# A change to a kernel

A Trainium2 kernel in raw Bass. Each change is traced through the code before it is run; then its result is given, and at the end why.

## The inputs

From the reference program:

~~~python
D_MODEL = 1024
BATCH = 1
SEQ = 256
DEPTH = 1
CHUNK = 64
Q_BLOCK = 128
EPS = 1e-6
FOX_HEADS = 4
FOX_DIM = 128
GDN_HEADS = 4
GDN_DK = 128
GDN_DV = 128
GDN_CONV = 4
SB_HEADS = 4
SB_DIM = 128
MEM_TOKENS = 256
MEM_HEADS = 4
MEM_DIM = 128
D_FF = 2816
FFN_CONV = 3
N_BRANCH = 3
FOX_W = FOX_HEADS * FOX_DIM
GDN_KW = GDN_HEADS * GDN_DK
GDN_VW = GDN_HEADS * GDN_DV
SB_W = SB_HEADS * SB_DIM
MEM_W = MEM_HEADS * MEM_DIM
IN_SPLITS = (
    FOX_W, FOX_W, FOX_W, FOX_HEADS,
    GDN_KW, GDN_KW, GDN_VW, GDN_HEADS, GDN_HEADS, GDN_VW,
    SB_W, SB_W, SB_W,
    N_BRANCH * D_MODEL,
)
N_IN = sum(IN_SPLITS)
D_MIX = D_MODEL
N_ATTN_HEADS = 8
ATTN_HEAD_DIM = 64
D_ATTN = N_ATTN_HEADS * ATTN_HEAD_DIM
D_POOL = D_MIX - D_ATTN
POOL_WINDOWS = (2, 4, 8, 16)
N_POOL_GROUPS = len(POOL_WINDOWS)
POOL_GROUP_DIM = D_POOL // N_POOL_GROUPS
D_IN = 3 * D_ATTN + D_POOL
MOBA_BLOCK = 256
MOBA_TOPK = 3
Q_CHUNK = 32
N_MEM = 256
XA_HEADS = 4
XA_HEAD_DIM = D_MODEL // XA_HEADS
def setup_inputs(seed=0):
    out = dict(first_inputs(seed))
    for name, value in second_inputs(seed + 1).items():
        if name != "x":
            out[name + "_2"] = value
    return out
def setup_inputs(seed=0):
    import zlib
    import numpy as np
    out = dict(_drawn_inputs(seed))
    spreads = {}
    factors = {'norm_mix': 3.277,
     'fox_qnorm': 8.0,
     'fox_knorm': 8.0,
     'gdn_onorm': 6.936,
     'gate_bias': 8.0,
     'norm_xq': 8.0,
     'norm_mem': 8.0,
     'mq_norm': 8.0,
     'mk_norm': 8.0,
     'norm_ffn': 12.602,
     'ffn_conv_b': 24.774,
     'ffn1_pre_g_2': 64.0,
     'ffn1_post_g_2': 64.0,
     'mix_pre_g_2': 48.081,
     'pool_scale_2': 56.432,
     'mix_post_g_2': 54.945,
     'xa_pre_g_2': 8.0,
     'mem_g_2': 6.633,
     'xa_post_g_2': 63.22,
     'ffn2_pre_g_2': 64.0,
     'ffn2_post_g_2': 64.0}
    for name, (base, spread) in spreads.items():
        noise = np.random.default_rng([zlib.crc32(name.encode()), seed]).standard_normal(out[name].shape)
        drawn = base * np.exp(spread * noise) if base else spread * noise
        out[name] = __import__('jax').numpy.asarray(drawn.astype(out[name].dtype))
    for name, factor in factors.items():
        out[name] = (out[name] * factor).astype(out[name].dtype)
    return out
~~~

## The kernel

This version passes the check below. Parts that the changes do not touch are left out, as marked.

~~~python
from contextlib import ExitStack
import numpy as np
import concourse.bass as bass
from concourse import mybir
F32 = mybir.dt.float32
F32R = mybir.dt.float32r
ALU = mybir.AluOpType
ACT = mybir.ActivationFunctionType
AX_X = mybir.AxisListType.X
P = 128
T = 256
NT = T // P
D = 1024
KD = D // P
HD = 128
NH = 4
DFF = 2816
KF = DFF // P
EPS = 1e-6
NEG = -1e30
# ... lines 21 to 26 stand in the diff
GA = GB + 4
GZ = GA + 4
SQ = GZ + 512
SK, SV = SQ + 512, SQ + 1024
GATES = SQ + 3 * 512
def param_columns():
    col, n = {}, 0
    for name, rows in [("norm_mix", 8), ("norm_xq", 8), ("norm_mem", 8), ("norm_ffn", 8), ("ffn1_pre_g_2", 8),
                       ("mix_pre_g_2", 8), ("xa_pre_g_2", 8), ("mem_g_2", 8), ("ffn2_pre_g_2", 8),
                       ("gdn_conv", 48), ("fox_qnorm", 1), ("fox_knorm", 1), ("gdn_onorm", 1),
                       ("mq_norm", 1), ("mk_norm", 1)]:
        col[name] = n
        n += rows
    first = n
    n = 128
    for name, rows in [("ffn_conv", 3 * 2 * KF), ("ffn_conv_b", 2 * KF), ("gate_bias", 24), ("pool_scale_2", 4)]:
        col[name] = n
        n += rows
    return col, first, n
class Plan:
    def __init__(self):
        self.steps, self.number, self.engine = [], {}, {}
        self.count = {"pe": 0, "act": 0, "dve": 0, "pool": 0}
        self.chunks, self.bank_read, self.bank_wait, self.ready, self.fresh = [], {}, {}, {}, {}
    def add(self, engine, name, *args):
        self.count[engine] += 1
        self.steps.append((engine, name, args))
        self.number[(name, *args)] = self.count[engine]
        self.engine[name] = engine
    def take(self, user, banks, reader):
        self.bank_wait[user] = [r for r in dict.fromkeys(self.bank_read.get(b) for b in banks) if r]
        for b in banks:
            self.bank_read[b] = reader
def build_chunks(w):
# ... lines 61 to 63 left out
    def cols(name, c0, x, banks, evac, **k):
        out.append(dict(kind="A", srcs=[((0, 256), kpn(w[name][:, c0:c0 + 256]))], x=x, banks=banks, evac=evac, **k))
    def vals(name, c0, x, evac, **k):
        for half in range(2):
            out.append(dict(kind="V", half=half, srcs=[((0, 512), kpn(w[name][512 * half:512 * half + 512, c0:c0 + 512]))],
                            x=x, banks=(2, 3), evac=evac if half else None, **k))
    def rows(name, n, x, evac):
        for j in range(n):
            out.append(dict(kind="R", j=j, last=j == n - 1, srcs=[((0, 1024), kpn(w[name][256 * j:256 * j + 256, :]))],
                            x=x, banks=(4, 5, 6, 7), evac=evac if j == n - 1 else None, name=name))
    win = "w_in"
    turn = 0
    for i in range(6):
        cols(win, GQ + 256 * i, "x", (turn % 2,), "conv", i=i)
        turn += 1
    out.append(dict(kind="S", srcs=[((0, 8), kpn(w[win][:, GB:GB + 8])), ((8, 12), kpn(w[win][:, FF:FF + 4])),
                                    ((12, P), kpn(w[win][:, GZ:GZ + P - 12]))], x="x", banks=(0,), evac="rows"))
    turn += 1
    for what, c0 in (("fq", FQ), ("fk", FK)):
        for i in range(2):
            cols(win, c0 + 256 * i, "x", (turn % 2,), "copy", to=what, i=i)
            turn += 1
    vals(win, FV, "x", "vcopy", to="fv")
    for what, c0 in (("sq", SQ), ("sk", SK)):
        for i in range(2):
            cols(win, c0 + 256 * i, "x", (turn % 2,), "copy", to=what, i=i)
            turn += 1
    vals(win, SV, "x", "vcopy", to="sv")
    for i in range(2):
        cols(win, GZ + 256 * i, "x", (turn % 2,), "gz", i=i)
        turn += 1
# ... lines 95 to 101 stand in the diff
    rows("w_out", 4, "x", "resid")
    for i in range(2):
        cols("w_mkv", 256 * i, "m1", (i,), "copy", to="mk", i=i)
    for i in range(2):
        cols("w_mq", 256 * i, "x", (i,), "copy", to="mq", i=i)
    vals("w_mkv", 512, "m1", "vcopy", to="mv")
    def xa_k(i):
        cols("xa_wkv_2", 256 * i, "m2", (i % 2,), "copy", to="xk", i=i)
    def xa_v(i):
        vals("xa_wkv_2", 1024 + 512 * i, "m2", "vcopy", to="xv%d" % i)
    xa_k(0)
    xa_k(1)
    rows("w_mo", 2, "ym", "resid")
    xa_k(2)
    def ffn(f, gate, up, down, c_up):
        for i in range(KF // 2):
            b = 2 * ((KF // 2 - 1 - i) % 4)
            cols(gate, 256 * i, "x", (b,), None, f=f, i=i, part="gate")
            cols(up, c_up + 256 * i, "x", (b + 1,), "ffn", f=f, i=i, part="up")
        rows(down, KF // 2, "h%d" % f, "resid" if f == 0 else "post")
    ffn(0, "w_up", "w_up", "w_down", DFF)
    xa_k(3)
    ffn(1, "ffn1_w_gate_2", "ffn1_w_up_2", "ffn1_w_down_2", 0)
# ... lines 125 to 127 left out
    for n, i in enumerate((0, 2, 1, 3)):
# ... lines 129 to 136 left out
    ffn(2, "ffn2_w_gate_2", "ffn2_w_up_2", "ffn2_w_down_2", 0)
# ... lines 138 to 140 left out
def build_plan(chunks):
    pl = Plan()
    pl.chunks = chunks
    n = len(chunks)
    side, late = [], []
    ready = {f"y{br}": [("yl", br)] for br in range(3)}
    ready["ym"] = [("ol", "mem", 2), ("ol", "mem", 3)]
    def hook(k=1):
        for chain in list(side):
            for _ in range(k):
# ... lines 151 to 166 left out
    def mm(c, k=1):
        ch = chunks[c]
        if ch["x"][0] == "h":
            pl.ready[c] = [("fl", int(ch["x"][1]), ch["j"])]
        elif ch["x"] in ("x", "m1", "m2"):
# ... lines 172 to 174 left out
        else:
            pl.ready[c] = ready[ch["x"]]
        split(c + LEAD)
        ev = ch["evac"]
        end = {"conv": ("cv_add", c), "copy": ("copy", c), "vcopy": ("copy", c), "gz": ("copy", c), "gate": ("copy", c),
               "rows": ("rows0",), "gated": ("gated", c), "resid": ("resid", c), "post": ("post2", c)}
        if ch["kind"] in "AOS":
            if "f" in ch:
                reader = ("cd", ch["i"]) if ch["f"] == 0 else ("fm" if ch["part"] == "up" else "fs", ch["f"], ch["i"])
            else:
                reader = end[ev]
            pl.take(("mm", c, 0), ch["banks"], reader)
        elif ch["kind"] == "V" and ch["half"] == 0:
            pl.take(("mm", c, 0), ch["banks"], ("copy", c + 1))
        elif ch["kind"] == "R" and ch["j"] == 0:
            e = c
            while not chunks[e]["last"]:
                e += 1
            pl.take(("mm", c, 0), ch["banks"], end[chunks[e]["evac"]][:1] + (e, 1))
# ... lines 194 to 199 stand in the diff
        if ev == "rows":
            pl.add("dve", "rows0")
        elif ev == "conv":
            pl.add("act", "cv_mul", c)
            pl.add("dve", "cv_add", c)
            late.append(("act", "cv_silu", c))
        elif ev in ("copy", "vcopy", "gz", "gate"):
            pl.add("act", "copy", c)
        elif ev == "gated":
            pl.add("dve", "gated", c)
        elif ev == "resid":
            for t in range(NT):
# ... lines 212 to 217 stand in the diff
            f, i = ch["f"], ch["i"]
            if f == 0:
                pl.add("act", "ca", i)
                pl.add("dve", "cd", i)
            rest = [("act", "fs", f, i), ("dve", "fm", f, i), ("act", "fh", f, i), ("dve", "fl", f, i)]
            if f == 0:
                late.extend(rest)
            else:
                for s in rest:
                    pl.add(*s)
        hook(k)
    def norm(name, into="x"):
        norm_scale(name)
        norm_turn(name, into)
    def norm_scale(name):
        for t in range(NT):
            pl.add("act", "ns", name, t)
        pl.add("act", "nr", name)
        for t in range(NT):
            pl.add("dve", "nd", name, t)
    def norm_turn(name, into):
        for j in range(4):
            pl.take(("nt", name, j), (j,), ("nl", name, j))
            pl.add("pe", "nt", name, j)
# ... lines 242 to 277 left out
    for _ in range(7):
        mm(c)
        c += 1
    pl.add("act", "tables", "rows")
# ... lines 282 to 292 left out
    for _ in range(4):
# ... lines 294 to 298 left out
    mm(c)
    mm(c + 1)
    c += 2
    for h in range(NH):
        b += attend("fox", h)
    if not any(chain is b for chain in side):
        side.append(b)
    for _ in range(6):
        mm(c)
        c += 1
    for h in range(NH):
        b += stick(h)
    if not any(chain is b for chain in side):
        side.append(b)
    for _ in range(2):
        mm(c)
        c += 1
    pl.add("act", "gzs")
    for _ in range(12):
        mm(c)
# ... lines 319 to 338 stand in the diff
        pl.add("dve", "mixl", q)
    ready["x"] = ("mixl",)
    pl.add("pool", "mem_load")
    mm(c)
    mm(c + 1)
    mm(c + 2)
    norm_scale("norm_mem")
    mm(c + 3)
    norm_turn("norm_mem", "m1")
    c += 4
    mm(c)
    mm(c + 1)
    c += 2
    norm("norm_xq")
    for j in ("mk0", "mk1"):
        side.append(hn(j))
    pl.add("pool", "mem2_load")
    for _ in range(2):
        mm(c)
        c += 1
    drain()
    side.append(hn("mq0") + hn("mq1"))
    mm(c)
    mm(c + 1)
    c += 2
    drain()
    norm("mem_g_2", "m2")
    for lane in range(2):
        side.append(attend("mem", lane) + attend("mem", lane + 2))
    mm(c)
    mm(c + 1)
    c += 2
    drain()
    mm(c)
    mm(c + 1)
    c += 2
    mm(c)
    c += 1
    norm("norm_ffn")
    pl.add("pool", "gain_load", 0)
# ... lines 379 to 392 stand in the diff
    pl.add("pool", "gain_load", 1)
    norm("mix_pre_g_2")
    pl.add("pool", "pool_tables")
    for _ in range(4):
        mm(c)
        c += 1
    for lane in range(2):
        side.append(sum((attend("moba", h) for h in range(lane, 8, 2)), []))
    for _ in range(4):
        mm(c)
        c += 1
    for g in range(4):
        pl.add("dve", "pl_win", g)
        hook()
    drain()
    for g in range(4):
        pl.add("pe", "pl_mm", g)
        pl.add("act", "pl_h", g)
        pl.add("dve", "pl_l", g)
    ready["y5"] = [("ol", "moba", 6), ("ol", "moba", 7), ("pl_l", 3)]
    for _ in range(4):
# ... lines 414 to 427 left out
    for _ in range(4):
# ... lines 429 to 432 left out
    for _ in range(KF + KF // 2):
# ... lines 434 to 437 left out
def two_blocks_kernel(nc, w, out):
    chunks = build_chunks(w)
    plan = build_plan(chunks)
    COL, n_first, n_cols = param_columns()
    with ExitStack() as fixed:
        def sb(name, shape, dt=F32, stack=fixed):
            return stack.enter_context(nc.sbuf_tensor(name, shape, dt))
# ... lines 445 to 447 left out
        x = sb("x_tok", [P, NT, D])
# ... lines 449 to 452 left out
        cmask = sb("cmask", [P, NT, T])
        pcol = sb("pcol", [P, 3 * P])
        small = sb("small", [P, 64])
        eps = small[:, 0:1]
        ms = small[:, 32:34]
        rn = small[:, 34:36]
        fbias, alog, dtb, ealog = (small[0:4, 36 + i:37 + i] for i in range(4))
        per_gate = small[0:4, 36:39]
        gsc = small[:, 40:41]
        nmx = [small[:, 42:44], small[:, 44:46]]
        rsm = [small[:, 46:48], small[:, 48:50]]
        rrc = [small[:, 50:52], small[:, 52:54]]
# ... lines 465 to 477 left out
        gcols = sb("gcols", [P, NT, 3, 4], stack=r1)
# ... lines 479 to 481 left out
        gates = sb("gates", [P, 24, T], stack=r1)
# ... lines 483 to 485 left out
        fv_ = sb("fv_", [P, NT, 512], stack=r1a)
        sv_ = sb("sv_", [P, NT, 512], stack=r1a)
# ... lines 488 to 499 left out
        for br in (2, 0, 1):
            ybh[br] = sb(f"ybh{br}", [P, NH, T], F32R, stack=r1b)
            ybl[br] = sb(f"ybl{br}", [P, NH, T], F32R, stack=r1b)
# ... lines 503 to 505 left out
        xs = sb("xs", [P, NT, D], stack=r2p)
        gain = sb("gain", [P, D], stack=r2p)
# ... lines 508 to 510 left out
        xv_ = sb("xv_", [P, NT, D], stack=r2p)
        r2 = ExitStack()
        memx = sb("memx", [P, NT, D], stack=r2)
# ... lines 514 to 516 left out
        mv_ = sb("mv_", [P, NT, 512], stack=r2)
# ... lines 518 to 533 left out
        bv_ = sb("bv_", [P, NT, 512], stack=r5)
# ... lines 535 to 543 left out
        banks = fixed.enter_context(nc.psum_tensor("banks", [P, 8, 512], F32))
        def bank(i):
            return banks[:, i, :]
        def sem(name):
            return fixed.enter_context(nc.semaphore(name))
        pe_done, act_done, dve_done, pool_done = (sem(s) for s in ("pe_done", "act_done", "dve_done", "pool_done"))
        DONE = {"pe": pe_done, "act": act_done, "dve": dve_done, "pool": pool_done}
        raw_in = [sem(f"raw_in{i}") for i in range(RING)]
        x_in, par_in, mem_in, mem2_in, gains_in, pw_in, out_done = (
            sem(s) for s in ("x_in", "par_in", "mem_in", "mem2_in", "gains_in", "pw_in", "out_done"))
        act_link, dve_link, pool_link = sem("act_link"), sem("dve_link"), sem("pool_link")
        def at(name, *args):
            return plan.number[(name, *args)]
        landed, used = [], [0] * RING
        for c, ch in enumerate(chunks):
# ... lines 559 to 561 left out
        LOG_EXP = "natural_log_exp_and_others"
        last = {ch["name"]: c for c, ch in enumerate(chunks) if ch["kind"] == "R"}
        LAST_ROWS = {"norm_xq": last["w_out"], "norm_ffn": last["w_mo"], "ffn1_pre_g_2": last["w_down"],
                     "mix_pre_g_2": last["ffn1_w_down_2"], "xa_pre_g_2": last["w_out_2"], "ffn2_pre_g_2": last["xa_wo_2"]}
        NORM_BEFORE = {"norm_xq": "norm_mem", "mem_g_2": "norm_xq", "norm_ffn": "mem_g_2", "ffn1_pre_g_2": "norm_ffn"}
        LAST_NORM = {last["ffn1_w_down_2"]: "ffn1_pre_g_2", last["w_out_2"]: "mix_pre_g_2", last["xa_wo_2"]: "xa_pre_g_2",
                     last["ffn2_w_down_2"]: "ffn2_pre_g_2"}
        POSTS = [c for c, ch in enumerate(chunks) if ch["evac"] == "post"]
        def width(ch):
            return {"A": 256, "S": 256, "V": 512, "O": 512, "R": 1024}[ch["kind"]]
        def chunk_of(to, i):
            return max(c for c, ch in enumerate(chunks)
                       if (ch.get("to") == to or ch["evac"] == to) and (i is None or ch.get("i") == i))
        def pair(f, i):
            cg, cu = (c for c, ch in enumerate(chunks) if ch.get("f") == f and ch.get("i") == i)
# ... lines 577 to 586 left out
        def gate_row(i):
            return gates[0:4, i, :]
        W2, E2, GBR, EBR = gates[0:4, 0:2, :], gates[0:4, 2:4, :], gate_row(4), gate_row(5)
        SP2, BETA, GLOG, TAIL, ETAIL, EGC, BEGC = gates[0:4, 6:8, :], *(gate_row(i) for i in range(8, 14))
        R12 = gates[0:12, 14, :]
        prow = gates[:, 0:3, 0:P]
        lev_tmp = [gates[:, 15, i * P:(i + 1) * P] for i in range(2)]
        xs1 = gates[:, 16:24, :].rearrange("p a b -> p (a b)").rearrange("p (t d) -> p t d", t=NT)
        XHL = {"x": (xh, xl), "m1": (mh, ml), "m2": (m2h, m2l), "ym": (y2h, y2l), "y5": (y5h, y5l),
               "h0": (hh, hl), "h1": (hh, hl), "h2": (hh, hl)}
        for br in range(3):
            XHL[f"y{br}"] = (ybh[br], ybl[br])
        NORM = {"norm_mix": (x, xh, xl), "norm_xq": (x, xh, xl), "norm_ffn": (x, xh, xl), "norm_mem": (memx, mh, ml),
# ... lines 600 to 638 left out
        def _(sp):
            sp.dma_start(x[:, :, :], w["x"].rearrange("(t p) d -> p t d", p=P)).then_inc(x_in, 16)
            sp.dma_start(prow, w["params"].rearrange("(j r) c -> r j c", r=P)).then_inc(par_in, 16)
            for c, ch in enumerate(chunks):
# ... lines 643 to 650 left out
            for t in range(NT):
                sp.wait_ge(dve_done, at("post2", len(chunks) - 1, t))
                sp.dma_start(out[t * P:(t + 1) * P, :], x[:, t, :]).then_inc(out_done, 16)
            sp.wait_ge(out_done, 16 * NT)
        @block.gpsimd
        def _(pool):
            linked = [0]
            def link(ins):
                linked[0] += 1
                ins.then_inc(pool_link, 1)
                pool.wait_ge(pool_link, linked[0])
# ... lines 662 to 664 left out
            def consts():
# ... lines 666 to 668 left out
                pool.memset(eps, EPS).then_inc(pool_done, 1)
            def consts2():
# ... lines 671 to 673 left out
                link(select(cmask[:, :, :], cmask[:, :, :], [[P, NT], [-1, T]], 0, 1, NEG))
# ... lines 675 to 703 left out
            def l_mask(t, l):
# ... lines 705 to 709 left out
                elif t:
                    pool.wait_ge(dve_done, at("r_s", 0, 1))
                pool.tensor_tensor(gMs[l % 2][:, :, :], gM[:, :, :], lev[:, l, :].unsqueeze(1).to_broadcast([P, NH, P]),
                                   ALU.mult).then_inc(pool_done, 1)
            def mem_load():
                pool.wait_ge(dve_done, at("mixl", 3))
                pool.dma_start(memx[:, :, :], w["mem"].rearrange("(t p) d -> p t d", p=P)).then_inc(mem_in, 16)
                pool.memset(small[:, 60:61], 0.0).then_inc(pool_done, 1)
            def gain_load(i):
                if i:
                    pool.wait_ge(dve_done, at("post2", POSTS[i - 1], 1))
# ... lines 721 to 723 left out
                pool.dma_start(gain[:, :], w[name].to_broadcast([P, D])).then_inc(gains_in, 16)
                pool.memset(small[:, 61:62], 0.0).then_inc(pool_done, 1)
            def mem2_load():
                pool.wait_ge(dve_done, at("nd", "norm_mem", 1))
                pool.dma_start(memx[:, :, :], w["mem_2"].rearrange("(t p) d -> p t d", p=P)).then_inc(mem2_in, 16)
                pool.memset(small[:, 62:63], 0.0).then_inc(pool_done, 1)
            def pool_tables():
                pool.wait_ge(dve_done, at("nl", "mix_pre_g_2", 3))
                pool.dma_start(poolw[:, :, :], w["pool_w_2"].rearrange("(g c) d -> c g d", c=P)).then_inc(pw_in, 16)
                link(pool.iota(dist[:, :, :], [[P, NT], [-1, T]], 0, 1, allow_small_or_imprecise_dtypes=True))
                link(select(dist[:, :, :], dist[:, :, :], [[P, NT], [-1, T]], 0, 1, -NEG))
# ... lines 735 to 741 left out
        def _(pe):
# ... lines 743 to 748 left out
            def mm(c, part):
                ch = chunks[c]
                slot, (Xh, Xl), b = c % RING, XHL[ch["x"]], ch["banks"]
# ... lines 752 to 759 left out
                if ch["kind"] in "SA":
# ... lines 761 to 766 left out
                    for k in ks:
                        if k % 2 == 0 and part == 0 and c in plan.fresh and plan.fresh[c]:
                            pe.wait_ge(dve_done, at(*plan.fresh[c], k // 2))
                        for i, (a, v) in enumerate(((wh, Xh), (wh, Xl), (wl, Xh))):
                            ins = pe.matmul(o, a[:, k, cols_], v[:, k, :],
                                            start=(k == 0 and i == 0), stop=(k == KD - 1 and i == 2))
                elif ch["kind"] == "O":
                    for m in range(2):
                        o = (2 * part + m) * P
                        for k in range(NH):
                            for i, (a, v) in enumerate(((wh, Xh), (wh, Xl), (wl, Xh))):
                                ins = pe.matmul(bank(b[part])[:, m * T:(m + 1) * T], a[:, k, o:o + P], v[:, k, :],
                                                start=(k == 0 and i == 0), stop=(k == NH - 1 and i == 2))
                elif ch["kind"] == "V":
                    for kk in range(2 * part, 2 * part + 2):
# ... lines 782 to 784 left out
                        for t in range(NT):
                            for i, (v, a) in enumerate(((Xh, wh), (Xh, wl), (Xl, wh))):
                                ins = pe.matmul(bank(b[t]), v[:, k, t * P:(t + 1) * P], a[:, kk, :],
                                                start=(k == 0 and i == 0), stop=(k == KD - 1 and i == 2))
                else:
# ... lines 790 to 792 left out
                    for t in range(NT):
                        for nb in range(2):
                            for i, (v, a) in enumerate(((Xh, wh), (Xh, wl), (Xl, wh))):
# ... lines 796 to 798 left out
            def nt(name, j):
                src = xs1 if name == "norm_mix" else xs
                pe.wait_ge(dve_done, at("nd", name, 1))
                for step in plan.bank_wait[("nt", name, j)]:
                    pe.wait_ge(DONE[plan.engine[step[0]]], at(*step))
                for k in range(2):
                    for t in range(NT):
# ... lines 806 to 814 left out
            def rows6():
                pe.wait_ge(dve_done, at("rows5"))
                pe.wait_ge(dve_done, at("params_c"))
                for t in range(NT):
                    for j, row in enumerate((BETA, BEGC, ETAIL)):
# ... lines 820 to 822 left out
            def hn_sum(job):
                dst, sq, rr, b, *_ = HN[job]
# ... lines 825 to 829 left out
                elif job in HN_BEFORE:
# ... lines 831 to 919 left out
            def sc(kind, h):
                s_, pt_, b, *_ = lane(kind, h)
# ... lines 922 to 929 left out
                elif kind == "mem":
                    pe.wait_ge(dve_done, at("hn_mul", "mq1"))
                elif kind == "moba":
# ... lines 933 to 935 left out
                for t in range(NT):
# ... lines 937 to 942 left out
                    elif kind == "mem":
                        ins = pe.matmul(o, mq_[:, h, q], mk_[:, h, :], start=True, stop=True)
                    elif kind == "moba":
# ... lines 946 to 951 left out
            def pt(kind, h):
                s_, pt_, b0, b, *_ = lane(kind, h)
# ... lines 954 to 957 left out
                for kb in range(2):
                    for t in range(NT):
# ... lines 960 to 962 left out
            def pv(kind, h):
                s_, pt_, b, *_ = lane(kind, h)
# ... lines 965 to 1004 left out
        def _(act):
            linked = [0]
            def link(ins):
                linked[0] += 1
                ins.then_inc(act_link, 1)
                act.wait_ge(act_link, linked[0])
            nc.scalar.preload_act_table_set(LOG_EXP)
            def tables(phase):
                ins = nc.scalar.preload_act_table_set(LOG_EXP)
                act.activation(small[:, 59:60], eps, ACT.Copy).then_inc(act_done, 1)
            def hi(c):
# ... lines 1016 to 1018 left out
                act.activation(whi[c % RING][:, :], raw[c % RING][:, :], ACT.Copy).then_inc(act_done, 1)
            def ns(name, t):
                src, junk = NORM[name][0], (xs1 if name == "norm_mix" else xs)
                if name == "norm_mix":
                    act.wait_ge(x_in, 16)
                elif name == "norm_mem":
                    act.wait_ge(mem_in, 16)
                elif name == "mem_g_2":
# ... lines 1027 to 1029 left out
                elif name in LAST_ROWS:
                    act.wait_ge(dve_done, at("post2", LAST_ROWS[name], t))
                if name in NORM_BEFORE:
                    act.wait_ge(pe_done, at("nt", NORM_BEFORE[name], 3))
                act.activation(junk[:, t, :], src[:, t, :], ACT.Square, accum_out=ms[:, t:t + 1]).then_inc(act_done, 1)
            def nr(name):
                act.wait_ge(pool_done, at("consts"))
                link(act.activation(rn, ms, ACT.Ln, bias=eps, scale=1.0 / D))
                act.activation(rn, rn, ACT.Exp, scale=-0.5).then_inc(act_done, 1)
            def nh(name, j):
                act.wait_ge(pe_done, at("nt", name, j))
                act.wait_ge(dve_done, at("params_c"))
                gname = name
                for k in range(2):
                    kt = 2 * j + k
                    ins = act.activation(NORM[name][1][:, kt, :], bank(j)[:, k * T:(k + 1) * T], ACT.Copy, scale=pcolumn(gname, kt))
# ... lines 1046 to 1057 left out
            def cv_mul(c):
                i = chunks[c]["i"]
                act.wait_ge(pe_done, at("mm", c, 1))
                dst = (gq_, gk_, gv_)[i // 2]
                for m in range(2):
                    ins = act.activation(dst[:, 2 * (i % 2) + m, :], bank(chunks[c]["banks"][0])[:, m * T:(m + 1) * T], ACT.Copy,
                                         scale=pcolumn("gdn_conv", 3 * 12 + 2 * i + m))
                ins.then_inc(act_done, 1)
            def cv_silu(c):
                i = chunks[c]["i"]
# ... lines 1068 to 1070 left out
            def copy(c):
                ch = chunks[c]
                act.wait_ge(pe_done, at("mm", c, 1))
                if ch["kind"] == "V":
                    for t in range(NT):
                        ins = act.activation(TO[ch["to"]][:, t, :], bank(ch["banks"][t]), ACT.Copy)
                elif ch["evac"] == "copy":
                    ins = act.activation(TO[ch["to"]][:, 2 * ch["i"]:2 * ch["i"] + 2, :],
                                         bank(ch["banks"][0]).rearrange("p (a b) -> p a b", a=2), ACT.Copy)
                elif ch["evac"] == "gz":
                    ins = act.activation(gz_[:, 2 * ch["i"]:2 * ch["i"] + 2, :],
                                         bank(ch["banks"][0]).rearrange("p (a b) -> p a b", a=2), ACT.Copy)
                else:
                    if ch["i"] == 0:
                        act.wait_ge(dve_done, at("rows7"))
                        act.wait_ge(pool_done, at("consts2"))
                    for m in range(2):
                        f = 2 * ch["i"] + m
                        ins = act.activation(gates[:, f, :], bank(ch["banks"][0])[:, m * T:(m + 1) * T], ACT.Identity,
                                             bias=pcolumn("gate_bias", f))
                ins.then_inc(act_done, 1)
            def gzs():
# ... lines 1093 to 1104 stand in the diff
                    pass
                act.activation(mat(sq), dst, ACT.Square).then_inc(act_done, 1)
            def hn_r(job):
                dst, sq, rr, b, g, inv, f, gate = HN[job]
                act.wait_ge(pe_done, at("hn_sum", job))
                if job in HN_BEFORE:
                    act.wait_ge(dve_done, at("hn_mul", HN_BEFORE[job]))
                link(act.activation(flat(rr[:]), bank(b), ACT.Ln, bias=eps, scale=inv))
                act.activation(flat(rr[:]), flat(rr[:]), ACT.Exp, scale=-0.5).then_inc(act_done, 1)
            def g_exp(t):
                act.wait_ge(dve_done, at("g_mask", t))
                act.activation(gM[:, :, :], gM[:, :, :], ACT.Exp)
                act.activation(gAT[:, :, :], gAT[:, :, :], ACT.Exp).then_inc(act_done, 1)
            def g_kb(t):
                act.wait_ge(pe_done, at("g_turn", t))
                act.wait_ge(dve_done, at("rows7"))
                for h in range(NH):
                    act.activation(gKb[:, h, :], bank(4)[:, h * P:(h + 1) * P], ACT.Copy, scale=gcols[:, t, 1, h:h + 1])
                    ins = act.activation(gKt[:, h, :], bank(4)[:, h * P:(h + 1) * P], ACT.Copy, scale=gcols[:, t, 2, h:h + 1])
                ins.then_inc(act_done, 1)
            def l_uc(t, l):
                act.wait_ge(pe_done, at("l_u", t, l))
                act.activation(gU[:, :, :], per_head(bank(4)), ACT.Copy).then_inc(act_done, 1)
            def g_w(t):
                act.wait_ge(pe_done, at("g_uw", t))
                act.activation(gU[:, :, :], per_head(bank(5)), ACT.Copy).then_inc(act_done, 1)
# ... lines 1131 to 1133 left out
            def r_oc(t, j):
                act.wait_ge(pe_done, at("r_o", t, j))
                s = slice(t * P + j * CH, t * P + (j + 1) * CH)
                act.activation(gq_[:, :, s], bank(5)[:, 0:NH * CH].rearrange("p (h e) -> p h e", h=NH), ACT.Copy).then_inc(act_done, 1)
            def ex(kind, h):
# ... lines 1139 to 1144 left out
                for t in range(NT):
                    ins = act.activation(s_[:, t * T:(t + 1) * T], src[:, t * T:(t + 1) * T], ACT.Exp, bias=nm[:, t:t + 1],
                                         scale=f, accum_out=rs[:, t:t + 1])
                ins.then_inc(act_done, 1)
            def pc(kind, h):
                s_, pt_, b0, b, *_ = lane(kind, h)
# ... lines 1151 to 1153 left out
                act.activation(pt_[:, :], bank(b), ACT.Copy).then_inc(act_done, 1)
            def oc(kind, h):
                s_, pt_, b, *_ = lane(kind, h)
                act.wait_ge(pe_done, at("pv", kind, h))
                if kind == "fox":
                    ins = act.activation(fq_[:, h, :], bank(b)[:, 0:T], ACT.Copy)
                elif kind == "mem":
                    ins = act.activation(y2h[:, h, :], bank(b)[:, 0:T], ACT.Copy)
                elif kind == "moba":
                    r = slice(64 * (h % 2), 64 * (h % 2) + 64)
                    ins = act.activation(y5h[r, h // 2, :], bank(b)[r, 0:T], ACT.Copy)
                else:
                    ins = act.activation(y5h[:, 2 * h:2 * h + 2, :], bank(b).rearrange("p (a b) -> p a b", a=2), ACT.Copy)
                ins.then_inc(act_done, 1)
            def z_e(h):
# ... lines 1169 to 1175 left out
                act.activation(S1[:, 0:n], bank(6)[:, 0:n], ACT.Copy, scale=f)
# ... lines 1177 to 1182 left out
            def z_oc(h):
                act.wait_ge(pe_done, at("z_o", h))
                act.activation(sq_[:, h, :], bank(6)[:, 0:T], ACT.Copy).then_inc(act_done, 1)
            def yh(br):
                act.wait_ge(pe_done, at("z_o", NH - 1))
                act.wait_ge(dve_done, at("hn_mul", "fk1"))
                if br == 1:
                    act.wait_ge(dve_done, at("hn_mul", "go1"))
                act.activation(ybh[br][:, :, :], (fq_, gq_, sq_)[br][:, :, :], ACT.Copy).then_inc(act_done, 1)
            def mixh(q):
                act.wait_ge(dve_done, at("mix", q))
                act.activation(xh[:, 2 * q:2 * q + 2, :], gates[:, 2 * q:2 * q + 2, :], ACT.Copy).then_inc(act_done, 1)
            def ca(i):
                cg, cu = pair(0, i)
                act.wait_ge(pe_done, at("mm", cu, 1))
                if i >= 2:
                    act.wait_ge(dve_done, at("fm", 0, i - 2))
                for a, c in enumerate((cg, cu)):
                    for m in range(2):
                        f = a * KF + 2 * i + m
                        ins = act.activation(CA[i % 2][:, a, m * T:(m + 1) * T], bank(chunks[c]["banks"][0])[:, m * T:(m + 1) * T],
                                             ACT.Identity, scale=pcolumn("ffn_conv", 2 * 2 * KF + f), bias=pcolumn("ffn_conv_b", f))
                ins.then_inc(act_done, 1)
            def fs(f, i):
                cg, cu = pair(f, i)
                if i >= 2:
                    act.wait_ge(dve_done, at("fl", f, i - 2))
                if f == 0:
                    act.wait_ge(dve_done, at("cd", i))
                    ins = act.activation(SG[i % 2][:, :], CA[i % 2][:, 0, :], ACT.Silu)
                else:
                    act.wait_ge(pe_done, at("mm", cg, 1))
                    ins = act.activation(SG[i % 2][:, :], bank(chunks[cg]["banks"][0]), ACT.Silu)
                ins.then_inc(act_done, 1)
            def fh(f, i):
                act.wait_ge(dve_done, at("fm", f, i))
# ... lines 1219 to 1228 stand in the diff
                act.activation(rn, rn, ACT.Exp, scale=-0.5).then_inc(act_done, 1)
            def pl_h(g):
                act.wait_ge(pe_done, at("pl_mm", g))
                act.activation(y5h[:, 4 + g, :], bank(4 + g)[:, 0:T], ACT.Copy, scale=pcolumn("pool_scale_2", g)).then_inc(act_done, 1)
            run(act, "act", locals())
        @block.vector
        def _(dve):
            linked = [0]
            def link(ins):
                linked[0] += 1
                ins.then_inc(dve_link, 1)
                dve.wait_ge(dve_link, linked[0])
            def lo(c):
                dve.wait_ge(act_done, at("hi", c))
                dve.tensor_tensor(wlo[c % RING][:, :], raw[c % RING][:, :], whi[c % RING][:, :], ALU.subtract).then_inc(dve_done, 1)
            def params_c():
                dve.wait_ge(pe_done, at("params"))
                link(dve.tensor_copy(pcol[:, :], bank(4)[:, 0:3 * P]))
                dve.tensor_scalar(gsc, pcolumn("fox_qnorm"), float(HD) ** -0.5, None, ALU.mult).then_inc(dve_done, 1)
            def nd(name, t):
                dst = xs1 if name == "norm_mix" else xs
                dve.wait_ge(act_done, at("nr", name))
                dve.tensor_scalar(dst[:, t, :], NORM[name][0][:, t, :], rn[:, t:t + 1], None, ALU.mult).then_inc(dve_done, 1)
            def nl(name, j):
                dve.wait_ge(act_done, at("nh", name, j))
                _, h_, l_ = NORM[name]
                for k in range(2):
                    kt = 2 * j + k
                    ins = dve.scalar_tensor_tensor(l_[:, kt, :], bank(j)[:, k * T:(k + 1) * T], pcolumn(name, kt), h_[:, kt, :],
                                                   ALU.mult, ALU.subtract)
                ins.then_inc(dve_done, 1)
            def rows0():
                dve.wait_ge(pe_done, at("mm", chunk_of("rows", None), 1))
                dve.tensor_copy(R12, bank(chunks[chunk_of("rows", None)]["banks"][0])[0:12, 0:T]).then_inc(dve_done, 1)
            def rows1():
# ... lines 1264 to 1267 left out
                dve.tensor_scalar(W2[:, 0, :], bank(5)[0:4, 0:T], fbias, -1.0, ALU.add, ALU.mult).then_inc(dve_done, 1)
            def rows3():
# ... lines 1270 to 1273 left out
                dve.tensor_scalar(SP2[:, 0, :], SP2[:, 0, :], -1.0, None, ALU.mult)
                link(dve.tensor_scalar(GLOG, SP2[:, 1, :], ealog, -1.0, ALU.mult, ALU.mult))
                one = ones[0:4, 0:1]
                dve.tensor_tensor_scan(cf[:, :], one.to_broadcast([4, T]), SP2[:, 0, :], 0.0, ALU.mult, ALU.add)
                for j in range(T // CH):
                    s = slice(j * CH, (j + 1) * CH)
                    ins = dve.tensor_tensor_scan(gc[:, s], one.to_broadcast([4, CH]), GLOG[:, s], 0.0, ALU.mult, ALU.add)
                link(ins)
                dve.tensor_scalar(ncf[:, :], cf[:, :], -1.0, None, ALU.mult)
                dve.tensor_scalar(ngc[:, :], gc[:, :], -1.0, None, ALU.mult)
# ... lines 1284 to 1286 left out
            def rows5():
                dve.wait_ge(act_done, at("rows4"))
                dve.tensor_tensor(BEGC, BETA, EGC, ALU.mult).then_inc(dve_done, 1)
# ... lines 1290 to 1293 left out
            def cv_add(c):
                i = chunks[c]["i"]
                dve.wait_ge(act_done, at("cv_mul", c))
                dst = (gq_, gk_, gv_)[i // 2]
                for s in (1, 2, 3):
                    for m in range(2):
                        d = dst[:, 2 * (i % 2) + m, s:T]
                        ins = dve.scalar_tensor_tensor(d, bank(chunks[c]["banks"][0])[:, m * T:(m + 1) * T - s],
                                                       pcolumn("gdn_conv", (3 - s) * 12 + 2 * i + m), d, ALU.mult, ALU.add)
# ... lines 1303 to 1305 left out
            def hn_mul(job):
                dst, sq, rr, b, g, inv, f, gate = HN[job]
                dve.wait_ge(act_done, at("hn_r", job))
                ins = dve.scalar_tensor_tensor(dst, dst, g if g is not None else f, mat(rr), ALU.mult, ALU.mult)
                if gate is not None:
                    dve.wait_ge(act_done, at("copy", chunk_of("gz", 1)))
                    link(ins)
                    ins = dve.tensor_tensor(dst, dst, gate, ALU.mult)
# ... lines 1314 to 1319 left out
            def g_m(t):
# ... lines 1321 to 1323 left out
                dve.tensor_tensor(gAT[:, :, :], per_head(bank(5)), gAT[:, :, :], ALU.mult)
                link(dve.tensor_tensor(gM[:, :, :], per_head(bank(4)), gM[:, :, :], ALU.mult))
                for h in range(NH):
                    ins = dve.scalar_tensor_tensor(gM[:, h, :], gM[:, h, :], gcols[:, t, 0, h:h + 1], strict[:, :], ALU.mult, ALU.mult)
                ins.then_inc(dve_done, 1)
            def g_vb(t):
                dve.wait_ge(pe_done, at("g_turn", t))
                for h in range(NH):
                    ins = dve.tensor_scalar(gVb[:, h, :], bank(5)[:, h * P:(h + 1) * P], gcols[:, t, 0, h:h + 1], None, ALU.mult)
# ... lines 1333 to 1347 left out
            def g_qg(t):
                dve.wait_ge(act_done, at("g_egc", t))
                s = slice(t * P, (t + 1) * P)
                dve.tensor_tensor(gq_[:, :, s], gq_[:, :, s], gX[:, :, :], ALU.mult).then_inc(dve_done, 1)
            def r_vn(t, j):
                r = slice(j * CH, (j + 1) * CH)
                dve.wait_ge(pe_done, at("r_ws", t, j))
                dve.tensor_tensor(gMs0[r, :, :], gM[r, :, :], per_head(banks[r, 4, :]), ALU.subtract).then_inc(dve_done, 1)
            def r_s(t, j):
                dve.wait_ge(pe_done, at("r_o", t, j))
                last = (j + 1) * CH - 1
                for h in range(NH):
                    ins = dve.scalar_tensor_tensor(gS[:, h, :], gS[:, h, :], gX[:, h, last:last + 1], bank(4)[:, h * P:(h + 1) * P],
                                                   ALU.mult, ALU.add)
                ins.then_inc(dve_done, 1)
            def sm(kind, h):
# ... lines 1364 to 1367 left out
                v = bank(b).rearrange("p (t k) -> p t k", t=NT)
# ... lines 1369 to 1371 left out
                elif kind == "moba":
                    dve.wait_ge(pool_done, at("pool_tables"))
                    link(dve.scalar_tensor_tensor(mat(s_), dist[:, :, :], -SLOPE[h] / FACTOR[kind], v, ALU.mult, ALU.add))
                    v = mat(s_)
                ins = dve.tensor_reduce(nm, v, AX_X, ALU.max, negate=True)
                if FACTOR[kind] != 1.0:
                    link(ins)
                    ins = dve.tensor_scalar(nm, nm, FACTOR[kind], None, ALU.mult)
                ins.then_inc(dve_done, 1)
            def pn(kind, h):
# ... lines 1382 to 1384 left out
                for t in range(NT):
                    ins = dve.tensor_scalar(s_[:, t * T:(t + 1) * T], s_[:, t * T:(t + 1) * T], rc[:, t:t + 1], None, ALU.mult)
                ins.then_inc(dve_done, 1)
            def ol(kind, h):
                s_, pt_, b, *_ = lane(kind, h)
# ... lines 1390 to 1392 left out
                elif kind == "moba":
                    r = slice(64 * (h % 2), 64 * (h % 2) + 64)
                    o, i, hi_ = y5l[r, h // 2, :], banks[r, b, 0:T], y5h[r, h // 2, :]
# ... lines 1396 to 1398 left out
            def z_lk(h):
                dve.wait_ge(act_done, at("z_e", h))
                n = T + P
                if h:
                    dve.wait_ge(pe_done, at("z_rc", h - 1))
                link(dve.scalar_tensor_tensor(PT1[:, 0:n], S1[:, 0:n], 0.0, PT1[:, 0:n], ALU.max, ALU.add))
                link(dve.tensor_scalar(PT1[:, 0:n], PT1[:, 0:n], -1.0, None, ALU.mult))
                for o in (0, T):
                    ins = dve.tensor_tensor(PT1[:, o:o + P], PT1[:, o:o + P], sbm[:, :], ALU.mult)
                ins.then_inc(dve_done, 1)
            def z_w(h):
                dve.wait_ge(pe_done, at("z_rc", h))
                n = T + P
                link(dve.tensor_tensor(S1[:, 0:n], S1[:, 0:n], bank(7)[:, 0:n], ALU.add))
                for o in (0, T):
                    ins = dve.tensor_tensor(S1[:, o:o + P], S1[:, o:o + P], sba[:, :], ALU.add)
                ins.then_inc(dve_done, 1)
            def yl_(br):
                dve.wait_ge(act_done, at("yh", br))
                dve.tensor_tensor(ybl[br][:, :, :], (fq_, gq_, sq_)[br][:, :, :], ybh[br][:, :, :], ALU.subtract).then_inc(dve_done, 1)
# ... lines 1419 to 1433 stand in the diff
                                  ALU.subtract).then_inc(dve_done, 1)
            def resid(c, t):
# ... lines 1436 to 1448 stand in the diff
                    for a, c in enumerate(pair(0, i)):
                        for m in range(2):
                            d = CA[i % 2][:, a, m * T + s:(m + 1) * T]
                            ins = dve.scalar_tensor_tensor(d, bank(chunks[c]["banks"][0])[:, m * T:(m + 1) * T - s],
                                                           pcolumn("ffn_conv", (2 - s) * 2 * KF + a * KF + 2 * i + m), d,
                                                           ALU.mult, ALU.add)
                    if s == 1:
                        link(ins)
                ins.then_inc(dve_done, 1)
            def fm(f, i):
                dve.wait_ge(act_done, at("fs", f, i))
                if f == 0:
                    other = CA[i % 2][:, 1, :]
                else:
                    other = bank(chunks[pair(f, i)[1]]["banks"][0])
                    dve.wait_ge(pe_done, at("mm", pair(f, i)[1], 1))
                dve.tensor_tensor(SG[i % 2][:, :], SG[i % 2][:, :], other, ALU.mult).then_inc(dve_done, 1)
            def fl(f, i):
                dve.wait_ge(act_done, at("fh", f, i))
                dve.tensor_tensor(hl[:, 2 * i:2 * i + 2, :], mat(SG[i % 2]), hh[:, 2 * i:2 * i + 2, :], ALU.subtract).then_inc(dve_done, 1)
            def pl_win(g):
# ... lines 1470 to 1479 left out
                link(dve.tensor_tensor(cur, cur, rcnt[:, g, :], ALU.mult))
                dve.tensor_tensor(pin[:, g, :], cur, pin[:, g, :], ALU.subtract).then_inc(dve_done, 1)
            def pl_l(g):
                dve.wait_ge(act_done, at("pl_h", g))
                dve.scalar_tensor_tensor(y5l[:, 4 + g, :], bank(4 + g)[:, 0:T], pcolumn("pool_scale_2", g), y5h[:, 4 + g, :],
                                         ALU.mult, ALU.subtract).then_inc(dve_done, 1)
            steps = dict(locals())
            steps["yl"] = yl_
            run(dve, "dve", steps)
def kernel(**inputs):
# ... lines 1490 to 1493 left out
    col, _, n = param_columns()
# ... lines 1495 to 1509 left out
~~~

## The check

Each version is built for the chip and then run in the instruction-level simulator with its race detector on. The run must end, and the outputs must be finite and agree with the reference within bounds. A version can fail by a data race, a semaphore race, a deadlock, NaN or inf, wrong values, a read of memory that it has not written, or a refusal by the build. The simulator fills memory that was never written with NaN and refuses most reads of bytes that still belong to an earlier tile.

## Change 1, to the kernel above

~~~diff
--- before.py
+++ after.py
@@ -21,6 +21,7 @@
 CH = 64
 RING = 3
 LEAD = 2
+BRANCHES = (2, 0, 1)
 FQ, FK, FV, FF = 0, 512, 1024, 1536
 GQ = 1540
 GB = GQ + 3 * 512
@@ -95,7 +96,8 @@
     for i in range(12):
         cols(win, GATES + 256 * i, "x", (turn % 2,), "gate", i=i)
         turn += 1
-    for br, name in ((2, "w_oc"), (0, "w_oa"), (1, "w_ob")):
+    for br in BRANCHES:
+        name = ("w_oa", "w_ob", "w_oc")[br]
         for i in range(2):
             out.append(dict(kind="O", srcs=[((0, 512), kpn(w[name][:, 512 * i:512 * i + 512]))], x="y%d" % br, br=br,
                             i=i, banks=(2 * i, 2 * i + 1), evac="gated"))
@@ -194,6 +196,8 @@
         for s in late:
             pl.add(*s)
         late.clear()
+        if ch["name"] in ("w_down", "ffn1_w_down_2", "ffn2_w_down_2") and ch["j"] == 1:
+            pl.add("act", "tables", ch["name"])
         pl.add("pe", "mm", c, 0)
         hook(k)
         pl.add("pe", "mm", c, 1)
@@ -212,6 +216,8 @@
                 pl.add("dve", "resid", c, t)
         elif ev == "post":
             pl.add("act", "post1", c)
+            for t in range(NT):
+                pl.add("dve", "post0", c, t)
             for t in range(NT):
                 pl.add("dve", "post2", c, t)
         elif ev == "ffn":
@@ -319,20 +325,25 @@
         c += 1
     while b:
         hook(1)
-    for br in (2, 0):
-        pl.add("act", "yh", br)
-        pl.add("dve", "yl", br)
-        if br == 2:
-            pl.add("act", "gsig")
-        for _ in range(2):
-            mm(c)
-            c += 1
     drain()
-    pl.add("act", "yh", 1)
-    pl.add("dve", "yl", 1)
-    for _ in range(2):
+    for nth, br in enumerate(BRANCHES):
+        if nth == 0:
+            pl.add("act", "yh", br)
+            pl.add("dve", "yl", br)
+        pl.add("act", "gsig", br)
         mm(c)
-        c += 1
+        if nth < 2:
+            pl.add("act", "yh", BRANCHES[nth + 1])
+            pl.add("dve", "yl", BRANCHES[nth + 1])
+        if nth == 1:
+            mm(c + 1)
+            pl.add("dve", "premix")
+        elif nth == 2:
+            pl.add("act", "tables", "blend")
+            mm(c + 1)
+        else:
+            mm(c + 1)
+        c += 2
     for q in range(4):
         pl.add("dve", "mix", q)
         pl.add("act", "mixh", q)
@@ -379,14 +390,12 @@
     for _ in range(KF + KF // 2):
         mm(c)
         c += 1
-    pl.add("act", "tables", "ffn1")
     mm(c)
     c += 1
     norm("ffn1_pre_g_2")
     for _ in range(KF + KF // 2):
         mm(c)
         c += 1
-    pl.add("act", "tables", "mix")
     mm(c)
     mm(c + 1)
     c += 2
@@ -1093,12 +1102,9 @@
                 act.activation(gz_[:, :, :], gz_[:, :, :], ACT.Silu)
                 nc.scalar.preload_act_table_set(LOG_EXP)
                 act.activation(small[:, 59:60], eps, ACT.Copy).then_inc(act_done, 1)
-            def gsig():
-                for br in (2, 0, 1):
-                    g = gates[:, 8 * br:8 * br + 8, :]
-                    act.activation(g, g, ACT.Sigmoid)
-                nc.scalar.preload_act_table_set(LOG_EXP)
-                act.activation(small[:, 59:60], eps, ACT.Copy).then_inc(act_done, 1)
+            def gsig(br):
+                g = gates[:, 8 * br:8 * br + 8, :]
+                act.activation(g, g, ACT.Sigmoid).then_inc(act_done, 1)
             def hn_sq(job):
                 dst, sq, rr, b, *_ = HN[job]
                 if job in ("mq0", "mk0"):
@@ -1219,10 +1225,9 @@
                 act.activation(hh[:, 2 * i:2 * i + 2, :], mat(SG[i % 2]), ACT.Copy).then_inc(act_done, 1)
             def post1(c):
                 act.wait_ge(pe_done, at("mm", c, 1))
-                act.wait_ge(pe_done, at("nt", LAST_NORM[c], 3))
-                nc.scalar.preload_act_table_set(LOG_EXP)
+                junk = XHL[chunks[c]["x"]][0]
                 for t in range(NT):
-                    ins = act.activation(xs[:, t, :], banks[:, 4 + 2 * t:6 + 2 * t, :].rearrange("p a b -> p (a b)"), ACT.Square,
+                    ins = act.activation(junk[:, 4 * t:4 * t + 4, :].rearrange("p a b -> p (a b)"), banks[:, 4 + 2 * t:6 + 2 * t, :].rearrange("p a b -> p (a b)"), ACT.Square,
                                          accum_out=ms[:, t:t + 1])
                 link(ins)
                 link(act.activation(rn, ms, ACT.Ln, bias=eps, scale=1.0 / D))
@@ -1419,15 +1424,17 @@
             def gated(c):
                 ch = chunks[c]
                 dve.wait_ge(pe_done, at("mm", c, 1))
-                dve.wait_ge(act_done, at("gsig"))
+                dve.wait_ge(act_done, at("gsig", ch["br"]))
                 for q in range(2):
                     g = gates[:, 8 * ch["br"] + 4 * ch["i"] + 2 * q:8 * ch["br"] + 4 * ch["i"] + 2 * q + 2, :]
                     ins = dve.tensor_tensor(g, g, bank(ch["banks"][q]).rearrange("p (a b) -> p a b", a=2), ALU.mult)
                 ins.then_inc(dve_done, 1)
+            def premix():
+                g = [gates[:, 8 * br:8 * br + 8, :] for br in BRANCHES[:2]]
+                dve.tensor_tensor(g[0], g[0], g[1], ALU.add).then_inc(dve_done, 1)
             def mix(q):
-                g = [gates[:, 8 * br + 2 * q:8 * br + 2 * q + 2, :] for br in range(3)]
-                link(dve.tensor_tensor(g[0], g[0], g[1], ALU.add))
-                dve.tensor_tensor(g[0], g[0], g[2], ALU.add).then_inc(dve_done, 1)
+                g = [gates[:, 8 * br + 2 * q:8 * br + 2 * q + 2, :] for br in (0, BRANCHES[0], BRANCHES[2])]
+                dve.tensor_tensor(g[0], g[1], g[2], ALU.add).then_inc(dve_done, 1)
             def mixl(q):
                 dve.wait_ge(act_done, at("mixh", q))
                 dve.tensor_tensor(xl[:, 2 * q:2 * q + 2, :], gates[:, 2 * q:2 * q + 2, :], xh[:, 2 * q:2 * q + 2, :],
@@ -1436,13 +1443,16 @@
                 dve.wait_ge(pe_done, at("mm", c, 1))
                 dve.tensor_tensor(x[:, t, :], x[:, t, :], banks[:, 4 + 2 * t:6 + 2 * t, :].rearrange("p a b -> p (a b)"),
                                   ALU.add).then_inc(dve_done, 1)
+            def post0(c, t):
+                dve.wait_ge(pe_done, at("mm", c, 1))
+                dve.wait_ge(pe_done, at("nt", LAST_NORM[c], 3))
+                dve.wait_ge(gains_in, 16 * (POSTS.index(c) + 1))
+                f = 0.5 if chunks[c]["name"] in ("ffn1_w_down_2", "ffn2_w_down_2") else 1.0
+                dve.scalar_tensor_tensor(xs[:, t, :], banks[:, 4 + 2 * t:6 + 2 * t, :].rearrange("p a b -> p (a b)"),
+                                         f, gain[:, :], ALU.mult, ALU.mult).then_inc(dve_done, 1)
             def post2(c, t):
                 dve.wait_ge(act_done, at("post1", c))
-                dve.wait_ge(gains_in, 16 * (POSTS.index(c) + 1))
-                f = 0.5 if chunks[c]["name"] in ("ffn1_w_down_2", "ffn2_w_down_2") else 1.0
-                link(dve.scalar_tensor_tensor(xs[:, t, :], banks[:, 4 + 2 * t:6 + 2 * t, :].rearrange("p a b -> p (a b)"),
-                                              rn[:, t:t + 1], gain[:, :], ALU.mult, ALU.mult))
-                dve.scalar_tensor_tensor(x[:, t, :], xs[:, t, :], f, x[:, t, :], ALU.mult, ALU.add).then_inc(dve_done, 1)
+                dve.scalar_tensor_tensor(x[:, t, :], xs[:, t, :], rn[:, t:t + 1], x[:, t, :], ALU.mult, ALU.add).then_inc(dve_done, 1)
             def cd(i):
                 dve.wait_ge(act_done, at("ca", i))
                 for s in (1, 2):
~~~

### Trace

1. The hunks, in order.
- Constant `BRANCHES = (2, 0, 1)`.
- `build_chunks`: the O chunks are built from `BRANCHES`; `name` is now assigned in the loop body; the dict keys and banks (0,1), (2,3) are unchanged.
- `mm` in `build_plan`: a new test on `ch["name"]` and `ch["j"]` adds an ACT `tables` step.
- `mm`, `ev == "post"`: DVE steps `post0(c, t)` are added between `post1` and `post2`.
- Blend section: `drain()` moves up, `gsig` becomes one step per branch, `premix` and `tables("blend")` are added; touches `gates`, `ybh`, `ybl`.
- `tables("ffn1")` and `tables("mix")` are removed.
- ACT `gsig(br)`: one sigmoid on 8 rows of `gates`, no table preload.
- ACT `post1`: the wait on `nt` and the preload go; the Square output moves from `xs` to `XHL[...][0]`; reads banks 4 to 7.
- DVE `gated`, `premix`, `mix`: new wait key, sums regrouped in `gates`.
- DVE `post0`, `post2`: `post0` reads banks 4 to 7 and `gain` and writes `xs`; `post2` applies `rn`.

2. Does every chunk that reaches `mm` carry the key `"name"`? The new line is `if ch["name"] in ("w_down", "ffn1_w_down_2", "ffn2_w_down_2") and ch["j"] == 1:`. It stands at the top level of `mm`, after `late.clear()`, so it runs for every `c`, and `ch["name"]` is the first operand evaluated. The writers of chunk dicts:
- `cols`: `dict(kind="A", srcs=..., x=x, banks=banks, evac=evac, **k)`. Here `name` is a positional parameter used only in `w[name]`; it does not go into `k`.
- `vals`: keys `kind, half, srcs, x, banks, evac` and `**k`; no `name`.
- `rows`: ends in `name=name`, the only printed constructor that sets the key.
- The S chunk and the O chunks: no `name`; the change still keeps `name` a local and does not add it to the dict.

3. First trip by hand. Chunk 0 comes from `cols(win, GQ + 256 * 0, "x", (0,), "conv", i=0)`, with keys `kind, srcs, x, banks, evac, i`. `build_plan` reaches `for _ in range(7): mm(c)`; these are the six conv chunks and the S chunk. In `mm(0)`: `ch["x"]` is `"x"`, `ev = "conv"`, `pl.take(("mm", 0, 0), (0,), ("cv_add", 0))`, the `late` list is flushed, and then `ch["name"]` is looked up in a plain dict that lacks it. Python raises `KeyError: 'name'`. `two_blocks_kernel` calls `build_plan(chunks)` on its second line, before any `sbuf_tensor` or instruction exists.

4. Could something add the key afterwards? Lines 125 to 127, 129 to 136 and 138 to 140 of `build_chunks` are left out, so they are not traced. The printed uses in the passing code are all guarded: `last = {ch["name"]: c ... if ch["kind"] == "R"}`, and `chunks[c]["name"]` in `post2` runs only for chunks with `evac == "post"`, which are R chunks. Optional keys are read elsewhere with `ch.get("to")`, `ch.get("i")`, `ch.get("f")` or `"f" in ch`. The new line has neither a `kind` guard nor `.get`. On the printed lines the plan cannot be built.

5. The remaining places, as if the plan were built. `post1` against `post0`: ACT waits `pe_done >= at("mm", c, 1)` and reads `banks[:, 4:6, :]` for t = 0, then `banks[:, 6:8, :]`. DVE `post0(c, 0)` waits on the same `mm`, on `nt` and on `gains_in`, and reads `banks[:, 4:6, :]` on all 128 partitions. No wait on `act_done` stands in `post0`; in the old code `post2` read these banks only after `at("post1", c)`. The Trainium skill, page "PSUM — Partial Sum Buffer", states that ScalarE and VectorE on one bank and quadrant at once collide, reads against reads included. This is a bank conflict on banks 4 to 7 at each of the four post chunks.

6. `post0` to `post2` on `xs`: the `link` between the write of `xs[:, t, :]` and its read is gone. The printed body of `post2` waits only on `act_done` for `post1`, which does not cover a DVE write. The queue runs `post0(0), post0(1), post2(0), post2(1)`, so one DVE op lies between each write and its read. The Trainium skill, page "VectorE: DVE Perf Modes", says a same-engine read after write is unsafe without a semaphore, and that one intervening op removed the stale read in measurement; no semaphore orders the pair, so it remains a possible race report.

7. `premix` and `mix`. Order: nth 0, br 2: `gated` writes rows 16 to 23. nth 1, br 0: `gated(c)` writes rows 0 to 3, `gated(c + 1)` rows 4 to 7, then `premix` reads rows 0 to 7 with no wait; hook steps are drained, so it follows the write of rows 6 and 7 directly. nth 2, br 1: rows 8 to 15; `mix(0)` reads rows 16, 17 and 8, 9 and writes rows 0, 1; `mix(3)` reads rows 22, 23 and 14, 15. The sum is (g2 + g0) + g1, the same three terms as before. The arithmetic holds, and the unlinked read in `premix` is a second possible race.

8. `gsig(br)` keys: `("gsig", 2)`, `("gsig", 0)`, `("gsig", 1)` are each added before the `mm` whose `gated` looks them up, so `at("gsig", ch["br"])` resolves and ACT reaches each one first. `yh(1)` waits on `hn_mul go1`, which is already planned once the earlier `drain()` has run. No cycle arises there.

9. `post` arithmetic: old x += f · (bank · rn · gain); new xs = bank · f · gain, x += xs · rn. These are equal up to rounding.

10. The `junk` output of `post1` is the high half of the chunk's own input (`hh`, `y5h`), rows 0 to 7, an operand of the matmuls just finished. The PE reads are covered by the wait on `at("mm", c, 1)`. The shapes of these tiles are declared in lines left out, so the range `4 * t:4 * t + 4` is not checked.

11. `tables` keys would be distinct (`"w_down"`, `"ffn1_w_down_2"`, `"ffn2_w_down_2"`, `"blend"`). The posts after `w_out_2` and `xa_wo_2` lose their preload and depend on the set left by the preceding attention exps.

12. Weighing. The lookup of step 3 happens while the plan is built, on every run, before any instruction is emitted, so it ranks first. The PSUM conflict of step 5 and the unlinked DVE reads of steps 6 and 7 lie behind it and would matter only if an unprinted line gave every chunk a `name`. The forecast is a failure at build time from `ch["name"]` on chunk 0; failing that, a data race.

Verdict before the run: the build refuses it (chance of passing: 2 in 100).

### Result

The version failed with a data race.

~~~text
PsumBankConflict: PSUM bank conflict (core 0): DVE READ(banks) and the earlier Activation READ(banks) both use PSUM bank 4, partitions 0-31, and nothing orders them: the earlier instruction is Activation instruction #509 and engine DVE is only synchronized with Activation instructions through #508.
Prior Instruction I-10464 : ACT Activation wait:S[pe_done]>=359 out=[dt.float32r@hh_set:[[5632, 128], [1, 1024]], dt.float32@small_set+32:[[64, 128], [1, 1]]] in=[dt.float32@banks_set+2048:[[4096, 128], [1, 1024]], 0, 1, 0] func=ActivationFunctionType.Square 
Current Instruction I-12208 : DVE TensorScalarPtr wait:S[gains_in]>=16 out=[dt.float32@xs_set:[[2048, 128], [1, 1024]]] in=[dt.float32@banks_set+2048:[[4096, 128], [1, 1024]], 0.5, dt.float32@gain_set:[[1024, 128], [1, 1024]]] op0=AluOpType.mult reverse0=False op1=AluOpType.mult reverse1=False apply_transpose=False is_tensor_scalar_addr=False is_scalar_tensor_tensor=True is_tensor_tensor_scan=False negate_second_output=False  update:S[dve_done]++1
~~~

## Trying a fix

Step 5 found it: DVE's `post0` reads PSUM bank 4 beside Activation #509, `post1`'s Square, while DVE is synchronized only through #508. A repair must order each bank pair, not await all of `post1`. Steps 6 and 7's unlinked reads get waits too.

~~~diff
--- before.py
+++ after.py
@@ -216,4 +216,6 @@
                 pl.add("dve", "resid", c, t)
         elif ev == "post":
+            for t in range(NT):
+                pl.add("act", "post_sq", c, t)
             pl.add("act", "post1", c)
             for t in range(NT):
@@ -1224,11 +1226,11 @@
                 act.wait_ge(dve_done, at("fm", f, i))
                 act.activation(hh[:, 2 * i:2 * i + 2, :], mat(SG[i % 2]), ACT.Copy).then_inc(act_done, 1)
-            def post1(c):
+            def post_sq(c, t):
                 act.wait_ge(pe_done, at("mm", c, 1))
                 junk = XHL[chunks[c]["x"]][0]
-                for t in range(NT):
-                    ins = act.activation(junk[:, 4 * t:4 * t + 4, :].rearrange("p a b -> p (a b)"), banks[:, 4 + 2 * t:6 + 2 * t, :].rearrange("p a b -> p (a b)"), ACT.Square,
-                                         accum_out=ms[:, t:t + 1])
-                link(ins)
+                act.activation(junk[:, 4 * t:4 * t + 4, :].rearrange("p a b -> p (a b)"), banks[:, 4 + 2 * t:6 + 2 * t, :].rearrange("p a b -> p (a b)"), ACT.Square,
+                               accum_out=ms[:, t:t + 1]).then_inc(act_done, 1)
+            def post1(c):
+                act.wait_ge(act_done, at("post_sq", c, NT - 1))
                 link(act.activation(rn, ms, ACT.Ln, bias=eps, scale=1.0 / D))
                 act.activation(rn, rn, ACT.Exp, scale=-0.5).then_inc(act_done, 1)
@@ -1431,4 +1433,5 @@
                 ins.then_inc(dve_done, 1)
             def premix():
+                dve.wait_ge(dve_done, at("premix") - 1)
                 g = [gates[:, 8 * br:8 * br + 8, :] for br in BRANCHES[:2]]
                 dve.tensor_tensor(g[0], g[0], g[1], ALU.add).then_inc(dve_done, 1)
@@ -1445,4 +1448,5 @@
                                   ALU.add).then_inc(dve_done, 1)
             def post0(c, t):
+                dve.wait_ge(act_done, at("post_sq", c, t))
                 dve.wait_ge(pe_done, at("mm", c, 1))
                 dve.wait_ge(pe_done, at("nt", LAST_NORM[c], 3))
@@ -1453,4 +1457,5 @@
             def post2(c, t):
                 dve.wait_ge(act_done, at("post1", c))
+                dve.wait_ge(dve_done, at("post0", c, t))
                 dve.scalar_tensor_tensor(x[:, t, :], xs[:, t, :], rn[:, t:t + 1], x[:, t, :], ALU.mult, ALU.add).then_inc(dve_done, 1)
             def cd(i):
~~~

Each `post_sq(c, t)` is a counted ACT step, so `post0(c, t)` reads its two banks only after ACT has left them; while `post0(c, 0)` reads banks 4 and 5, ACT can only be on 6 and 7. ACT never waits on `post0`, so no cycle arises. The step counts follow the plan. The remaining risk is a fault behind the first one, likely in left-out lines or in `post1`'s scratch tile. Chance of passing: 85 in 100.

The patched version passed the check.

The run confirms the patch as a whole, not on a chip: it cures the conflict, while `post0(c, 0)` may still overlap the second Square. "not await all of `post1`" is a choice: awaiting it would also cure. Given up is each `post0`'s overlap with the Square on its own banks, which the rule forbids. `nr` reads `ms` after `ns` with no printed wait, `run` being left out.

## Why change 1 failed

The rule is in the Trainium skill, page "PSUM — Partial Sum Buffer": ScalarE and VectorE must not access one bank and quadrant at once, reads against reads included. Before the change, the DVE read of these banks stood in `post2`, behind `dve.wait_ge(act_done, at("post1", c))`. The fault is real on a chip when the two reads overlap (not run): that page reports status 1004 and mostly wrong data for colliding readers.

The trace in hindsight. Step 5 found the fault and the missing wait. The error is the ranking. Step 3 says "Python raises `KeyError: 'name'`", and step 12 forecasts "a failure at build time from `ch["name"]` on chunk 0". Both are false: the plan was built, and the same test on `ch["name"]` stands in the patched version. The key is likely added in a left-out part of `build_chunks`.

Step 4 noted those gaps, yet closed with "On the printed lines the plan cannot be built". It assumed that a dict reaches `mm` as its constructor left it. The printed code could not confirm or refute that, but it marks lines left out between the last `ffn(2, ...)` call and `build_plan`. The lookup was therefore an open question. The conflict of step 5 rested on the printed waits of `post1` and `post0`, and should have ranked first.

Step 6's "no semaphore orders the pair" and step 7's "with no wait" are not supported, because `run`, which is handed the steps, is left out. The patched version has explicit waits there and in `premix`, so its run does not show whether they were needed.

Step 10 left the `junk` range open; for `hh` the message gives 5632 elements per partition, which covers 8 × 256 = 2048.

To carry over. When a PSUM read is moved ahead of the wait that ordered it after another engine's access, list the banks and quadrants each engine touches and, where both match, find a semaphore that orders the two, since two reads also collide. A missing dict key inferred from a partly printed builder ranks below a fault that the printed waits show in full.
